# A change to a kernel

A Trainium2 kernel in raw Bass. Each change is traced through the code before it is run; then its result is given, and at the end why.

## The inputs

From the reference program:

~~~python
D_MODEL = 1024
BATCH = 1
SEQ = 512
DEPTH = 1
CHUNK = 64
N_MEM = 256
EPS = 1e-6
ROPE_THETA = 10000.0
NEG = -1e30
A_HEADS = 4
A_DK = 64
A_DV = 2 * A_DK
A_QK_W = A_HEADS * 2 * A_DK
A_WIDTH = A_HEADS * A_DV
Q_BLOCK = 128
B_HEADS = 8
B_DH = 64
B_WIDTH = B_HEADS * B_DH
B_LEFT_CHUNKS = 8
B_MAX_REL = 256
X_HEADS = 4
X_DH = D_MODEL // X_HEADS
D_FF = -(-(8 * D_MODEL) // (3 * 256)) * 256
OFF_QA = 0
OFF_KA = OFF_QA + A_QK_W
OFF_VA = OFF_KA + A_QK_W
OFF_QB = OFF_VA + A_WIDTH
OFF_KB = OFF_QB + B_WIDTH
OFF_VB = OFF_KB + B_WIDTH
OFF_GA = OFF_VB + B_WIDTH
OFF_GB = OFF_GA + D_MODEL
IN_COLS = OFF_GB + D_MODEL
GRID_W = 64
CTX_LEN = 256
D_HYENA = 512
D_GLA = D_MODEL - D_HYENA
GLA_HEADS = 4
GLA_DK = D_GLA // 2
GLA_DV = D_GLA
GLA_HEAD_DK = GLA_DK // GLA_HEADS
GLA_HEAD_DV = GLA_DV // GLA_HEADS
GATE_RANK = 16
GATE_NORMALIZER = 16.0
GLA_CHUNK = 64
SHORT_CONV = 3
FILTER_EMB = 33
FILTER_BANDS = (FILTER_EMB - 1) // 2
FILTER_HIDDEN = 64
FAST_DECAY_PCT = 0.3
def setup_inputs(seed=0):
    out = dict(first_inputs(seed))
    for name, value in second_inputs(seed + 1).items():
        if name != "x":
            out[name + "_2"] = value
    return out
def setup_inputs(seed=0):
    import zlib
    import numpy as np
    out = dict(_drawn_inputs(seed))
    spreads = {}
    factors = {'lam_k1': 3.595,
     'lam_q2': 3.807,
     'rel_bias': 8.0,
     'norm_cross_g': 8.0,
     'norm_mem_g': 6.595,
     'ctx_2': 3.68,
     'c_ctx_2': 4.791,
     'conv_b_2': 3.777,
     'gk_b_fwd_2': 8.0,
     'gk_w_bwd_2': 3.787,
     'gk_b_bwd_2': 8.0,
     'gla_norm_2': 8.0,
     'norm_ffn_g': 5.65,
     'norm_mlp_2': 3.799}
    for name, (base, spread) in spreads.items():
        noise = np.random.default_rng([zlib.crc32(name.encode()), seed]).standard_normal(out[name].shape)
        drawn = base * np.exp(spread * noise) if base else spread * noise
        out[name] = __import__('jax').numpy.asarray(drawn.astype(out[name].dtype))
    for name, factor in factors.items():
        out[name] = (out[name] * factor).astype(out[name].dtype)
    return out
~~~

## The kernel

This version passes the check below. Parts that the changes do not touch are left out, as marked.

~~~python
import collections
from contextlib import ExitStack
import concourse.bass as bass
import numpy as np
from concourse import mybir
ALU = mybir.AluOpType
ACT = mybir.ActivationFunctionType
AX = mybir.AxisListType
F32 = mybir.dt.float32
F32R = mybir.dt.float32r
P = 128
D = 1024
DT = D // P
S = 512
ST = S // P
MEM = 256
EPS = 1e-6
# ... lines 18 to 20 left out
A_HEADS, A_DK = 4, 64
B_HEADS, B_DH = 8, 64
# ... lines 23 to 30 left out
HT = D_HY // P
G_HEADS = 4
# ... lines 33 to 36 left out
EMB, HID = 33, 64
# ... lines 38 to 49 left out
SLOTS = 3
ADA = (("v", 4), ("v", 5), ("p", 0), ("v", 6), ("v", 7), ("p", 1), ("v", 8), ("v", 9), ("p", 2), ("v", 10), ("v", 11), ("p", 3))
ADA_USES = (("p", 2, 8), ("p", 5, 14), ("s", 0, 17), ("p", 8, 20), ("p", 11, 26), ("s", 1, 29))
SLAB_KT = 8
# ... lines 54 to 72 left out
        self.slot, self.turn = u % SLOTS, u // SLOTS
# ... lines 74 to 76 left out
        self.eng, self.sem, self.n = eng, sem, 0
# ... lines 78 to 82 left out
    def step(self, ins):
        self.mark(ins)
        self.settle()
def build(nc, t, out):
    ctx = ExitStack()
    with ctx:
# ... lines 89 to 96 left out
        def sem(name):
            return ctx.enter_context(nc.semaphore(name))
        raw = [place(f"raw{i}", [P, SLAB_KT, P]) for i in range(SLOTS)]
        WH = [place(f"WH{i}", [P, SLAB_KT, P], F32R) for i in range(SLOTS)]
        WL = [place(f"WL{i}", [P, SLAB_KT, P], F32R) for i in range(SLOTS)]
# ... lines 102 to 104 left out
        hH = place("hH", [P, DT, S], F32R)
        hL = place("hL", [P, DT, S], F32R)
        r_at = top[0]
        r = place("r", [P, S])
        acc = place("acc", [P, S])
        tmp = [place(f"tmp{i}", [P, S]) for i in range(4)]
        ident = place("ident", [P, P])
        ones = place("ones", [P, P])
        vec = place("vec", [P, VECS])
        cS = place("cS", [P, DT, 2])
        mod = place("mod", [P, 48, 2])
        gain = place("gain", [P, 4, DT])
# ... lines 117 to 119 left out
        tok_r = place("tok_r", [P, 12])
        head_r4 = place("head_r4", [P, G_HEADS, ST])
        nrm = place("nrm", [P, HT])
# ... lines 123 to 231 left out
        yH = hz("yH", 0, [P, DT, S], F32R)
        yL = hz("yL", 16, [P, DT, S], F32R)
# ... lines 234 to 236 left out
        ps = ctx.enter_context(nc.psum_tensor("ps", [P, 8, S], F32))
        def bank(i, n=S, m=P):
# ... lines 239 to 297 left out
        st = {s_.name: s_ for s_ in stages}
# ... lines 299 to 307 left out
        at = {(un.stage.name, un.i): un for un in U_}
        outs, in_bank, made = 0, {}, collections.Counter()
        parts = [Stage("sa", HT, 2, None), Stage("sb", HT, 2, None, (1, 2, 0))]
        for un in U_:
# ... lines 312 to 337 left out
        unit_done = sem("unit_done")
        bank_free = sem("bank_free")
        res = {n: sem("res_" + n) for n in
# ... lines 341 to 346 left out
        vec_t, x_t, x_sq, x_c, x_acc, stat_sum, stat_v, stat_r = (
# ... lines 348 to 359 left out
        scored, maxed, exped, normed, turned, kept, pv_done = (
# ... lines 361 to 368 left out
        gate_in, gate_h, gate_ok = (sem("gate_" + n) for n in ("in", "high", "ok"))
# ... lines 370 to 374 left out
        res_sq = {n: sem("square_" + n) for n in ("out", "co", "dn2", "wo", "m2_3")}
        md_t, md_h, md_ok = (sem(n) for n in ("md_t", "md_h", "md_ok"))
        g_mm, g_y, g_ln, g_cum, g_ex, g_arg, g_qk, g_done = (
# ... lines 378 to 392 stand in the diff
            c = VEC_AT[name]
            return vec[:, c + i:c + i + 1]
        A_ITEMS, B_ITEMS, C_ITEMS = A_HEADS * ST, B_HEADS * ST, X_HEADS * ST
# ... lines 396 to 414 left out
        QUERY_PIECES = (4, 3, 4, 3, 4, 3, 3, 4, 4, 4, 4)
        def cross_some(s_):
            if s_ >= len(QUERY_PIECES):
                return []
            lo = sum(QUERY_PIECES[:s_])
            found = collections.OrderedDict()
            for n in range(lo, lo + QUERY_PIECES[s_]):
                found.setdefault(at["cq", 3 + n // DT], []).append(n % DT)
            return list(found.items())
        def cross_ended(s_):
            return [un for un, some in (cross_some(s_) if s_ >= 0 else []) if some[-1] == DT - 1]
        FILL = [(at[name, i], p) for name, i in WEAVE for p in ((0, 1) if name == "hyp" else (None,))]
        KEND_STEP, STATE_STEP, FB_STEP = (2, 3, 4, 5), (6, 8, 10, 11), (12, 15)
        O_STEP, HEAD_STEP, TURN_STEP = (14, 19), (16, 17, 21, 23), (17, 17, 18, 18)
        O_BANK = (2, 5, 2, 3)
        PAIR_STEP = [1 + FILL.index((at["uu", HT + k], None)) for k in range(HT)]
# ... lines 431 to 436 stand in the diff
            return ((at["uu", HT + k].bank, at["uu", HT + k + 2].bank), (at["uu", k].bank, at["uu", k + 2].bank))
        block = ctx.enter_context(nc.Block())
        def fetch_ada(eng, n, tiles):
            at_col = ADA[n][1] * S
            for k in tiles:
# ... lines 442 to 444 left out
        def _(sp):
            sp.dma_start(ident[:], t["k_square"][0]).then_inc(tok_in, 16)
            sp.dma_start(gain_rows[:], t["norm_mix_g"].rearrange("a (n p) -> (a n) p", p=P)).then_inc(tok_in, 16)
            def load_ada(n, part):
                if (n, part) == (0, 0):
                    sp.wait_ge(unit_done, first_u("gu"))
                fetch_ada(sp, n, (4 * part, 4 * part + 2))
            def load(lo, hi):
                for un in U_[lo:hi]:
                    if un.u >= SLOTS:
                        sp.wait_ge(low_done, un.u - (SLOTS - 1))
                    s_ = un.stage
                    dst = wide(raw[un.slot]) if s_.wide else raw[un.slot][:, 0:s_.kt, 0:width(s_)]
                    sp.dma_start(dst, s_.source(un.i)).then_inc(slab_in[un.slot], 16)
                    if s_.name == "gu" and 0 <= un.i - SLOTS < 4:
                        load_ada((un.i - SLOTS) // 2, (un.i - SLOTS) % 2)
            for e in range(DT // 2):
                some = slice(2 * e * P, (2 * e + 2) * P)
                sp.dma_start(tok[:, :, some], t["x"][0].rearrange("(t p) d -> p t d", p=P)[:, :, some]).then_inc(tok_q[e], 16)
# ... lines 464 to 470 left out
            for name, n in VEC_ROWS:
                c = VEC_AT[name]
                side, c = (0, c) if c < VEC_SPLIT else (1, c - VEC_SPLIT)
                src = t[name]
                while len(src.shape) > 1:
                    src = src.rearrange("a b -> (a b)") if len(src.shape) == 2 else src.rearrange("a b c -> (a b c)")
# ... lines 477 to 502 left out
        def _(pool):
            pool.memset(ones[:], 1.0).then_inc(const_in, 1)
            for un in U_:
# ... lines 506 to 516 left out
                for n, (name, i, one, two, less, both) in enumerate(UNFOLD):
                    if un is at[name, i]:
                        if n == 0:
                            pool.wait_ge(bank_free, at["sb", 3].out + 1)
                        pool.tensor_tensor(spec[:, less, :], spec[:, one, :], spec[:, two, :], ALU.subtract).then_inc(const_in, 1)
                        pool.wait_ge(const_in, CONSTS_IN + 2 * n + 1)
                        pool.tensor_tensor(spec[:, both, :], spec[:, one, :], spec[:, two, :], ALU.add).then_inc(const_in, 1)
# ... lines 524 to 531 left out
        def _(act):
            own = Own(act, own_a)
            def high(u):
                if u >= len(U_):
                    return
                un = U_[u]
                act.wait_ge(slab_in[un.slot], un.turn * 16 + 16)
                if u >= SLOTS:
                    act.wait_ge(unit_done, u - SLOTS + 1)
                s_, n = un.stage, width(un.stage)
                if s_.name == "grp":
                    act.activation(quarters(WH[un.slot])[:, :, 0:3, :], three(raw[un.slot]), ACT.Copy).then_inc(high_done, 1)
# ... lines 544 to 551 stand in the diff
            def prep_tile(n0, k, dst):
                act.wait_ge(x_t, n0 + k + 1)
                act.activation(dst, bank(3 + k % 2, MEM), ACT.Copy).then_inc(x_c, 1)
            def side_square(src, squares, c, n):
                act.activation(squares[:], src, ACT.Square, accum_out=tok_r[:, c:c + 1]).then_inc(x_sq, 1)
                act.wait_ge(x_sq, n)
            def side_root(name, c):
                act.wait_ge(stat_v, stat_no[name] + 1)
                act.activation(tok_r[:, c:c + 2], tok_r[:, c:c + 2], ACT.Sqrt).then_inc(tok_rr, 1)
            def side_keep(name, dst):
                act.wait_ge(stat_sum, stat_no[name] + 1)
# ... lines 563 to 565 left out
            def stat(name, dst, n=S):
                root_table()
                act.wait_ge(stat_v, stat_no[name] + 1)
                act.activation(dst[:, 0:n], tmp[3][:, 0:n], ACT.Sqrt).then_inc(stat_r, 1)
            def squared(un, g=None, second=None):
                name, i = un.stage.name, un.i
                act.wait_ge(bank_free, un.out + 1)
                if i >= 2:
                    act.wait_ge(res[name], i if g else i - 1)
                act.activation(tmp[i % 2][:], x[:, i, :], ACT.Square).then_inc(res_sq[name], 1)
                if second:
                    act.activation(tmp[2 + i % 2][:], x[:, i, :], ACT.Square, scale=vcol(second, i)).then_inc(res_sq[name], 1)
                if g:
                    act.activation(hH[:, i, :], x[:, i, :], ACT.Identity, scale=vcol(g, i)).then_inc(res_high[name], 1)
# ... lines 580 to 629 left out
            def exp_ab(g):
# ... lines 631 to 633 left out
                if kind == "a":
                    if n >= 4:
                        act.wait_ge(turned["ab"], g - 3)
                    for c in range(2):
                        ins = act.activation(pA[n % 4][:, c, 0:nk], bank(3 + 2 * (n % 2) + c, nk), ACT.Exp,
                                             bias=tiny[:, k + c:k + c + 1], scale=A_DK ** -0.5,
                                             accum_out=tiny[:, 8 + k + c:9 + k + c])
                else:
                    ins = act.activation(pB[n % 4][:, 0:nk], pB[n % 4][:, 0:nk], ACT.Exp,
                                         bias=tiny[:, k:k + 1], scale=1.0, accum_out=tiny[:, 8 + k:9 + k])
# ... lines 644 to 792 left out
            for i in range(8):
# ... lines 794 to 802 left out
                if i == 4:
                    act.wait_ge(row_out, 16 * len(ADA_USES))
                    act.dma_start(mod_rows2[:], mod2_dram[:, :].rearrange("b (m p) -> (b m) p", p=P)).then_inc(mod_in, 16)
                    for q in range(2):
                        for e in range(2):
                            first = 32 * (2 * q + e)
                            act.dma_start(mod_rows[:, 4 * e + 2 * q:4 * e + 2 * q + 2, :],
                                          mod_dram[first:first + 2, :].rearrange("c (m p) -> m c p", p=P)).then_inc(mod_in, 16)
            def high_ab(un):
                if un.i % 2:
# ... lines 813 to 816 left out
                    ins.then_inc(ab_h, 1)
                    for j in range(2):
                        ins = act.activation(ab2[j][:], ab[j][:], ACT.Square)
                    ins.then_inc(ab_sq, 1)
            follow("dn1", high_ab)
            follow("dn2", lambda un: squared(un, second="norm_final_g"))
            def modulate(n0, shift, dh, tiles=range(DT)):
                for k in tiles:
                    act.wait_ge(md_t, DT + n0 // 2 + k + 1)
                    act.activation(dh[:, k, :], scaled(n0, k, S), ACT.Identity, bias=shift(k)).then_inc(md_h, 1)
            def context_high(tiles):
                for k in tiles:
                    act.activation(cH[:, k, :], ctxT[:, k, :], ACT.Identity, bias=mod[:, k, 1:2]).then_inc(md_h, 1)
            def keep_spec(un, dst):
                if un.i < HT - 1:
                    act.wait_ge(spec_done, (HT - 1) * "ab".index(un.stage.name[1]) + un.i + 1)
                else:
                    high(un.u + SLOTS)
                act.activation(dst, bank(un.bank), ACT.Copy).then_inc(bank_free, 1)
            shift_1 = lambda k: mod[:, k, 0:1]
# ... lines 837 to 839 left out
                keep_spec(at["sa", i], spec[:, i, :])
            act.wait_ge(stat_v, stat_no["mix2"] + 1)
            act.activation(tok_r[:, 0:8], tok_r[:, 0:8], ACT.Sqrt).then_inc(tok_rr, 1)
            keep_spec(at["sa", 3], spec[:, 3, :])
# ... lines 844 to 851 stand in the diff
                a = cum[g]
                act.wait_ge(g_y, g + 1)
                own.step(act.activation(a[:], lg[g % 2][:], ACT.Abs))
                own.step(act.activation(a[:], a[:], ACT.Exp, scale=-1.0))
                act.activation(a[:], a[:], ACT.Ln, bias=ones[:, 0:1]).then_inc(g_ln, 1)
            def exps(g):
# ... lines 858 to 861 left out
                act.activation(ex[e][:], a[:, 0:S], ACT.Exp, scale=LOG_SCALE)
                act.activation(ex[e + 1][:], a[:, 0:S], ACT.Exp, scale=-LOG_SCALE).then_inc(g_ex, 1)
# ... lines 864 to 871 left out
                act.activation(arg[g % 2][:], arg[g % 2][:], ACT.Exp, scale=LOG_SCALE).then_inc(g_ex, 1)
# ... lines 873 to 876 left out
            def conv_middle(un):
# ... lines 878 to 884 left out
                act.activation(dst, bank(un.bank), ACT.Identity, scale=vcol("conv_w_2", 12 + tile),
                               bias=vcol("conv_b_2", tile)).then_inc(conv_t, 1)
            def keep_o(j):
# ... lines 888 to 895 stand in the diff
                    for b, q in zip(banks, places):
                        act.activation(YH[:, q, :], bank(b), ACT.Copy).then_inc(y_h, 1)
            for name, i in (("ogp", 0), ("ogp", 1), ("grp", 0), ("ogp", 2), ("ogp", 3)):
                high(at[name, i].u + SLOTS)
# ... lines 900 to 904 left out
            high(at["kp", 0].u + SLOTS)
            soft(1)
            high(at["kp", 1].u + SLOTS)
# ... lines 908 to 917 left out
            for s_ in range(len(FILL) + 1):
# ... lines 919 to 938 left out
                if un is at["hyp", 3]:
                    high_Y(0)
                if un is at["uu", 1]:
                    act.wait_ge(gh_y, G_HEADS)
                    for k in range(HT):
                        act.activation(yH[:, HT + k, :], og[:, k, :], ACT.Copy).then_inc(og_h, 1)
            high_Y(1)
            follow("inv")
            act.wait_ge(x_moved, 16)
            act.dma_start(x[:], x_dram[:]).then_inc(x_moved, 16)
            for c in range(HT):
# ... lines 950 to 959 stand in the diff
                    act.wait_ge(fin_t, un.i - 1)
                act.activation(tmp[2 + un.i % 2][:], x[:, un.i, :], ACT.Identity, scale=vcol("norm_final_2", un.i)).then_inc(fin_h, 1)
            def hidden_high(q):
                def one(un):
                    act.wait_ge(bank_free, un.out + 1)
                    act.activation(mH[q % 2][:, un.i, :], tmp[un.i % 3][:], ACT.Square).then_inc(m_high, 1)
                return one
            for name, q in (("m1_0", 0), ("m1_1", 1), ("m2_0", 0), ("m1_2", 2), ("m2_1", 1), ("m1_3", 3),
                            ("m2_2", 2), ("m2_3", 3)):
                if name == "m2_3":
                    root_table()
# ... lines 971 to 977 stand in the diff
        @block.tensor
        def _(pe):
            def prep_tile(src, tiles, n0, k):
                if k >= 2:
                    pe.wait_ge(x_c, n0 + k - 1)
                for i in range(tiles):
                    ins = pe.transpose(ps[:, 3 + k % 2, i * P:(i + 1) * P], src[:, i, k * P:(k + 1) * P], ident[:])
                ins.then_inc(x_t, 1)
            def stat(done):
                pe.wait_ge(res[done], DT)
                pe.matmul(bank(7), ones[:], acc[:], start=True, stop=False)
                pe.wait_ge(res_sq[done], DT)
                pe.matmul(bank(7), ones[:], tmp[1][:], start=False, stop=True).then_inc(stat_sum, 1)
            def token_sums(src, c0, b=7):
                for tt in range(ST):
                    ins = pe.matmul(ps[:, b, c0 + tt:c0 + tt + 1], src[:, tt * P:(tt + 1) * P], ones[:, 0:1],
                                    start=True, stop=True, skip_group_check=True)
                return ins
            def spread(b, c0, n=ST):
                for tt in range(n):
                    ins = pe.transpose(ps[:, b, tt * P:(tt + 1) * P], tok_r[:, c0 + tt:c0 + tt + 1].to_broadcast([P, P]), ident[:])
                return ins
# ... lines 1000 to 1023 left out
            def begin(un):
                pe.wait_ge(low_done, un.u + 1)
                if un.free:
                    pe.wait_ge(bank_free, un.free)
# ... lines 1028 to 1034 left out
            def opening(name, rh, rl, order, ready, group, high_first=None):
                first = [at[name, j] for j in range(group)]
# ... lines 1037 to 1052 left out
            def after_opening(name, rh, rl, order, ready, group=1, high_first=None):
                opening(name, rh, rl, order, ready, group, high_first)
                units(name, rh, rl, S, group)
            def tiles(n0=0, n=DT):
                return [(n0 + k + 1, k) for k in range(n)]
            def units(name, rh, rl, n=S, lo=0, hi=None):
                for i in range(lo, st[name].n if hi is None else hi):
                    unit(at[name, i], rh, rl, n)
# ... lines 1061 to 1067 left out
            def keep_busy(b, n):
                for _ in range(n):
                    pe.matmul(ps[:, b, 0:P], ones[:], ones[:], start=True, stop=True)
# ... lines 1071 to 1190 left out
            def turn_ab(m):
# ... lines 1192 to 1195 left out
                src = pA[n % 4][:, 0, :] if kind == "a" else pB[n % 4][:]
# ... lines 1197 to 1356 left out
            def filter_mm(i):
# ... lines 1358 to 1361 left out
                for e in range(2):
                    w, src = (fw[:, i, :], fh[(i - 1) % 2][0:HID, :]) if i else (fw[0:EMB, 0, :], zT[:])
# ... lines 1364 to 1608 left out
            def inverse(e, q, c):
# ... lines 1610 to 1614 left out
                if c == 3:
                    ins.then_inc(unit_done, 1)
# ... lines 1617 to 1624 left out
            wo = [at["wo", i] for i in range(3)]
            def attention_half(un):
                begin(un)
                for c in range(HT):
                    pe.wait_ge(y2_ok, c + 1)
                    piece(un, yH, yL, [HT + c], c, DT)
            attention_half(wo[0])
            spread(7, 0).then_inc(rr_mm, 1)
            pe.wait_ge(bank_free, first_out("wo"))
            for c in range(HT):
                for tt in range(HT):
                    ins = pe.transpose(ps[:, 3 + c, tt * P:(tt + 1) * P], yt[:, tt, c * P:(c + 1) * P], ident[:])
                ins.then_inc(yt_mm, 1)
            attention_half(wo[1])
            attention_half(wo[2])
            for c in range(HT):
# ... lines 1641 to 1660 stand in the diff
                    after_opening(name, mH[q % 2], mL[q % 2], tiles(DT * q), res["m1"])
                else:
                    opening(name, mH[1], mL[1], tiles(DT * q), res["m1"], 1)
                    for i in range(1, DT):
                        unit(at[name, i], mH[1], mL[1])
                        turn_final(i - 1)
            pe.wait_ge(res["m2_3"], DT - 1)
            token_sums(acc, 0).then_inc(stat_sum, 1)
            pe.wait_ge(res_sq["m2_3"], DT)
            token_sums(tmp[1], 0, 5).then_inc(stat_sum, 1)
            turn_final(DT - 1)
        @block.vector
        def _(dve):
            own = Own(dve, own_v)
            def taken(un):
                dve.wait_ge(bank_free, un.out + 1)
            def each(name, one, lo=0, hi=None):
                for i in range(lo, st[name].n if hi is None else hi):
                    one(at[name, i])
            def stat(name, n=S, sum_bank=7):
                dve.wait_ge(stat_sum, stat_no[name] + 1)
                own.step(dve.tensor_scalar(tmp[3][:, 0:n], bank(sum_bank, n), 1.0 / D, EPS, ALU.mult, ALU.add))
                dve.reciprocal(tmp[3][:, 0:n], tmp[3][:, 0:n]).then_inc(stat_v, 1)
# ... lines 1684 to 1734 left out
            def times_r(dst, rr=r, n=S):
                def one(un):
# ... lines 1737 to 1768 left out
            def max_ab(g):
# ... lines 1770 to 1777 left out
                else:
                    if n >= 4:
                        dve.wait_ge(turned["ab"], g - 3)
                    own.step(dve.tensor_tensor_reduce(
                        out=pB[n % 4][:, 0:nk], in0=bank(3 + n % 3, nk), in1=bias_t[:, h, 0:nk][:, ::-1],
                        scale=float(B_DH) ** -0.5, scalar=-3.0e38, op0=ALU.add, op1=ALU.max,
# ... lines 1784 to 1807 left out
            def y_low(k):
                src, yh, yl = (qA, yaH, yaL) if k < 4 else (qB, ybH, ybL)
# ... lines 1810 to 1812 left out
            for g in range(STEPS):
# ... lines 1814 to 1828 left out
                if HEAD_STEPS[0] <= g < HEAD_STEPS[0] + 4 * A_HEADS:
                    h, c = (g - HEAD_STEPS[0]) // 4, (g - HEAD_STEPS[0]) % 4
                    some = tmp[h][:, c * P:(c + 1) * P]
# ... lines 1832 to 1851 left out
            def side_stat(c, n):
                dve.wait_ge(x_sq, n)
                own.step(dve.tensor_scalar(tok_r[:, c:c + 2], tok_r[:, c:c + 2], 1.0 / D, EPS, ALU.mult, ALU.add))
                dve.reciprocal(tok_r[:, c:c + 2], tok_r[:, c:c + 2]).then_inc(stat_v, 1)
            for k in range(DT):
                for j in range(2):
                    un = at["up", 2 * k + j]
                    dve.wait_ge(unit_done, un.u + 1)
                    dve.wait_ge(sig_done, 2 * k + j + 1)
                    dve.tensor_tensor(tmp[2 * j][:], bank(un.bank), gates[:, j * DT + k, :], ALU.mult).then_inc(bank_free, 1)
                    taken(un)
# ... lines 1863 to 1866 left out
                if k == 5:
                    side_stat(8, 10)
                dve.wait_ge(sum_ok, k + 1)
                dve.wait_ge(mg_high, k + 1)
# ... lines 1871 to 1877 stand in the diff
                    xm = x[:, un.i, :]
                    dve.wait_ge(unit_done, un.u + 1)
                    if scale is None:
                        dve.tensor_tensor(xm, bank(un.bank), xm, ALU.add).then_inc(bank_free, 1)
                    else:
                        dve.scalar_tensor_tensor(xm, bank(un.bank), scale(un.i), xm, ALU.mult, ALU.add).then_inc(bank_free, 1)
                    taken(un)
                    if ahead:
                        ahead(un.i)
                    if not squares:
                        if after:
                            after(un.i)
                        return
                    if un.i == DT - 1 and not g:
                        if after:
                            after(un.i)
                        return
                    if g:
                        dve.wait_ge(res_high[done], un.i + 1)
                        low(xm, vcol(g, un.i), hH[:, un.i, :], hL[:, un.i, :]).then_inc(res[done], 1)
                        if un.i < DT - 1:
                            dve.wait_ge(res_sq[done], un.i + 1)
                            own.settle()
                            own.mark(dve.tensor_tensor(acc[:], acc[:], tmp[un.i % 2][:], ALU.add))
                        return
                    dve.wait_ge(res_sq[done], (2 if second else 1) * (un.i + 1))
                    if second:
                        own.mark(dve.tensor_tensor(acc2[:], acc2[:], tmp[2 + un.i % 2][:], ALU.add))
                    dve.tensor_tensor(acc[:], acc[:], tmp[un.i % 2][:], ALU.add).then_inc(res[done], 1)
# ... lines 1907 to 1913 stand in the diff
            each("mk", one, 0, 3)
            stat("cross")
            each("mk", one, 3)
            for e in range(2):
                values("mv", 9 + e, [(vc[:, tt, e * S:(e + 1) * S], None, tok_r[:, 8 + tt:9 + tt], True) for tt in range(2)], 4 * e)
            dve.wait_ge(stat_r, stat_no["cross"] + 1)
# ... lines 1920 to 1999 left out
            def filter_rows(un_i):
# ... lines 2001 to 2013 left out
                dve.wait_ge(ab_h, tt + 1)
                for j in range(2):
                    ins = rest(ab[j][:], abH[:, j, tt, :], abL[:, j, tt, :])
                ins.then_inc(ab_l, 1)
                dve.wait_ge(ab_l, tt + 1)
                dve.wait_ge(ab_sq, tt + 1)
                own.step(dve.tensor_tensor(nsum[:], nsum[:], ab2[0][:], ALU.add))
                dve.tensor_tensor(nsum[:], nsum[:], ab2[1][:], ALU.add).then_inc(nsum_ok, 1)
                dve.wait_ge(nsum_ok, tt + 1)
# ... lines 2023 to 2027 left out
            for c in range(2):
                dve.tensor_tensor(mod[:, 0:16, c].rearrange("p (b e m) -> p e b m", e=2, m=2),
                                  ps[:, 5, c * 16:(c + 1) * 16].rearrange("p (e b m) -> p e b m", e=2, m=2),
                                  b_ada[:, 0:16].rearrange("p (b e m) -> p e b m", e=2, m=2), ALU.add)
            dve.tensor_tensor(mod[:, 16:48, 0], ps[:, 5, 32:64], b_ada[:, 16:48], ALU.add).then_inc(mod_ok, 1)
            dve.wait_ge(mod_ok, 1)
            for c, (name, m, col) in enumerate((("norm_mix_2", 8, 0), ("norm_mix_2", 8, 1), ("norm_mlp_2", 32, 0))):
                own.mark(dve.scalar_tensor_tensor(gain[:, c, :], mod[:, m:m + DT, col], 1.0,
# ... lines 2036 to 2038 left out
            own.step(dve.tensor_tensor(gain[:, 3, :], gain[:, 0, :], vec[:, c:c + DT], ALU.mult))
            own.step(dve.memset(acc2[:], 0.0))
            def filter_norm(un_i):
# ... lines 2042 to 2048 stand in the diff
                    for k in (2 * un_i, 2 * un_i + 1):
                        dve.scalar_tensor_tensor(ctxT[:, k, :], ctxT[:, k, :], gain[:, 1, k:k + 1], rc[:],
                                                 ALU.mult, ALU.mult).then_inc(md_t, 1)
            dve.wait_ge(stat_r, stat_no["ctx"] + 1)
            residual("dn2", done="dn2", second="norm_final_g", after=beside_norms)
            dve.wait_ge(stat_sum, stat_no["mix2_early"] + 1)
            own.mark(dve.tensor_scalar(tok_r[:, 0:4], ps[:, 7, 0:4], 1.0 / D, EPS, ALU.mult, ALU.add))
            own.step(dve.tensor_scalar(tok_r[:, 4:8], ps[:, 7, 4:8], 1.0 / D, None, ALU.mult))
            dve.wait_ge(stat_sum, stat_no["mix2"] + 1)
            own.mark(dve.scalar_tensor_tensor(tok_r[:, 0:4], ps[:, 4, 0:4], 1.0 / D, tok_r[:, 0:4], ALU.mult, ALU.add))
            own.step(dve.scalar_tensor_tensor(tok_r[:, 4:8], ps[:, 4, 4:8], 1.0 / D, tok_r[:, 4:8], ALU.mult, ALU.add))
            own.step(dve.reciprocal(tok_r[:, 0:4], tok_r[:, 0:4]))
# ... lines 2061 to 2063 left out
            dve.tensor_tensor(tok_r[:, 4:8], tok_r[:, 4:8], tok_r[:, 0:4], ALU.mult).then_inc(stat_v, 2)
            dve.wait_ge(rr_mm, 1)
            def modulate(n0, which, shift):
                for k in range(DT + 1):
                    if k < DT:
                        if n0 + k >= 3:
                            dve.wait_ge(md_ok, n0 + k - 2)
                        if n0 == 0 and k in (3, 4):
                            dve.wait_ge(bank_free, at["sb", k - 2].out + 1)
                        dve.scalar_tensor_tensor(scaled(n0, k, S), x[:, k, :], gain[:, which, k:k + 1], bank(6),
                                                 ALU.mult, ALU.mult).then_inc(md_t, 1)
                    if k >= 1:
                        q = k - 1
                        dve.wait_ge(md_h, n0 + k)
                        dve.scalar_tensor_tensor(hL[:, q, :], scaled(n0, q, S), shift(q), hH[:, q, :].bitcast(F32),
                                                 ALU.add, ALU.subtract).then_inc(md_ok, 1)
                dve.wait_ge(md_ok, n0 + DT)
# ... lines 2081 to 2110 left out
            def gate_in_(g):
                dve.wait_ge(g_mm, g + 1)
                bias = vcol("gk_b_fwd_2" if g < 2 else "gk_b_bwd_2", g % 2)
# ... lines 2114 to 2117 left out
            def sums(g):
# ... lines 2119 to 2215 left out
            def norm_heads(j):
                pair = head_r4[:, 2 * j:2 * j + 2, :]
                for h in (2 * j, 2 * j + 1):
                    dve.wait_ge(o_sq, h + 1)
# ... lines 2220 to 2227 stand in the diff
                                      head_r4[:, h, :, None].to_broadcast([P, ST, P]), ALU.mult).then_inc(gh_scaled, 1)
            def gate_head(h):
                dve.wait_ge(gh_turned, h + 1)
                dve.scalar_tensor_tensor(og[:, h, :], bank(7), vcol("gla_norm_2"), og[:, h, :], ALU.mult, ALU.mult).then_inc(gh_y, 1)
# ... lines 2232 to 2239 left out
            def product(k):
# ... lines 2241 to 2243 left out
                dve.wait_ge(unit_done, re_un.u + 1)
# ... lines 2245 to 2249 left out
                dve.wait_ge(unit_done, im_un.u + 1)
                own.step(dve.tensor_tensor(im[:], us, kr, ALU.mult))
                own.step(dve.tensor_tensor(us, us, ks, ALU.mult))
                dve.tensor_tensor(us if k >= 2 else re[:], re[:], us, ALU.subtract).then_inc(bank_free, 1)
# ... lines 2254 to 2291 left out
            for k in range(HT):
                dve.wait_ge(og_h, k + 1)
                dve.tensor_tensor(yL[:, HT + k, :], og[:, k, :], yH[:, HT + k, :].bitcast(F32), ALU.subtract).then_inc(y2_ok, 1)
            for e in range(2):
# ... lines 2296 to 2302 stand in the diff
                dve.wait_ge(yc_h, c + 1)
                dve.tensor_tensor(yL[:, c, :], tmp[2 + c % 2][:], yH[:, c, :].bitcast(F32), ALU.subtract).then_inc(y2_ok, 1)
            for c in range(HT):
                if c >= 2:
# ... lines 2307 to 2310 left out
                own.step(dve.scalar_tensor_tensor(by_token(tmp[1][:]), bank(3 + c).rearrange("p (e j m) -> p j m e", e=2, j=2),
                                                  nrm[:, c:c + 1], by_token(wk[:, c, :]), ALU.mult, ALU.add))
# ... lines 2313 to 2318 left out
            dve.wait_ge(rr_mm, 2)
# ... lines 2320 to 2322 left out
                rescale(k)
            def rescale_ahead(i):
                if i + 5 < DT:
                    rescale(i + 5)
# ... lines 2327 to 2340 stand in the diff
                    dve.wait_ge(unit_done, un.u + 1)
                    dve.tensor_scalar(tmp[i % 3][:], bank(un.bank), 0.0, None, ALU.max).then_inc(bank_free, 1)
                    taken(un)
                    own.step(dve.tensor_tensor(tmp[3][:], tmp[i % 3][:], tmp[i % 3][:], ALU.mult))
                    dve.wait_ge(m_high, DT * q + i + 1)
                    rest(tmp[3][:], mH[q % 2][:, i, :], mL[q % 2][:, i, :]).then_inc(res["m1"], 1)
                    dve.wait_ge(res["m1"], DT * q + i + 1)
            for name, q in (("m1_0", 0), ("m1_1", 1), ("m2_0", 0), ("m1_2", 2), ("m2_1", 1), ("m1_3", 3),
# ... lines 2349 to 2351 left out
                else:
                    residual(name, lambda i: mod[:, 40 + i, 0:1], squares=(q == 3),
                             done="m2_3" if q == 3 else None,
                             after=(lambda i: keep_final(i - 1) if i else None) if q == 3 else None)
            dve.wait_ge(stat_sum, stat_no["fin2_early"] + 1)
            own.step(dve.tensor_scalar(tiny[:, 0:4], ps[:, 7, 0:4], 1.0 / D, EPS, ALU.mult, ALU.add))
            dve.wait_ge(stat_sum, stat_no["fin2"] + 1)
# ... lines 2359 to 2365 stand in the diff
def tables():
    i = np.arange(P)
    swap_m = np.zeros((P, P))
    swap_m[i ^ 32, i] = 1
# ... lines 2370 to 2376 left out
    tt = np.arange(S)
# ... lines 2378 to 2384 left out
    for c, m in enumerate((cos_m, sin_m)):
        for i in range(4):
            for q in range(2):
                some = in_halves[(2 * (i // 2) + q) * P:(2 * (i // 2) + q + 1) * P]
                spectrum[c, :, 2 * i + q, :] = m[some, i % 2 * P:(i % 2 + 1) * P]
    inverse = np.zeros((2, P, 8, P))
    for e in range(2):
        for j in range(2):
            some = tt[256 * j + e:256 * (j + 1):2]
# ... lines 2394 to 2435 left out
~~~

## The check

Each version is built for the chip and then run in the instruction-level simulator with its race detector on. The run must end, and the outputs must be finite and agree with the reference within bounds. A version can fail by a data race, a semaphore race, a deadlock, NaN or inf, wrong values, a read of memory that it has not written, or a refusal by the build. The simulator fills memory that was never written with NaN and refuses most reads of bytes that still belong to an earlier tile.

## Change 1, to the kernel above

~~~diff
--- before.py
+++ after.py
@@ -378,15 +378,16 @@
             sem("gla_" + n) for n in ("mm", "y", "ln", "cum", "ex", "arg", "qk", "done"))
         kend_mm, kend_kept, state_mm, state_ok, fb_mm, att_ok, o_mm, o_sq = (
             sem(n) for n in ("kend_mm", "kend_kept", "state_mm", "state_ok", "fb_mm", "att_ok", "o_mm", "o_sq"))
-        gh_v, gh_r, gh_scaled, gh_turned, gh_y = (sem("gla_head_" + n) for n in ("v", "r", "scaled", "turned", "y"))
+        gh_scaled, gh_turned, gh_y = (sem("gla_head_" + n) for n in ("scaled", "turned", "y"))
         f_mm, f_arg, f_sin, f_out = (sem("filt_" + n) for n in ("mm", "arg", "sin", "out"))
-        ab_done, ab_sq, ab_h, ab_l, nsum_ok, nrm_mm, nrm_v, nrm_r = (
-            sem(n) for n in ("ab_done", "ab_sq", "ab_h", "ab_l", "nsum_ok", "nrm_mm", "nrm_v", "nrm_r"))
+        ab_done, ab_sq, ab_h, ab_l, nsum_ok, nrm_mm, norm_v, norm_r = (
+            sem(n) for n in ("ab_done", "ab_sq", "ab_h", "ab_l", "nsum_ok", "nrm_mm", "norm_v", "norm_r"))
         x_moved, conv_t, tok_rr, rr_mm = (sem(n) for n in ("x_moved", "conv_t", "tok_rr", "rr_mm"))
         w_ok, wt_mm, wt_h, wt_l, y_t, y_h, y_l, yt_mm, y2_ok = (
             sem(n) for n in ("w_ok", "wt_mm", "wt_h", "wt_l", "y_t", "y_h", "y_l", "yt_mm", "y2_ok"))
         fin_h, fin_t, fin_c, fin_out = (sem(n) for n in ("fin_h", "fin_t", "fin_c", "fin_out"))
         fin_dve, fin_act = sem("fin_scaled_dve"), sem("fin_scaled_act")
+        half_done, half_kept = sem("half_done"), sem("half_kept")
         STATS = ["x", "mem", "cross", "ffn", "ctx", "mix2_early", "mix2", "mlp2_early", "mlp2", "fin2_early", "fin2"]
         stat_no = {n: i for i, n in enumerate(STATS)}
         def vcol(name, i=0):
@@ -431,6 +432,9 @@
         def ended_at(s_):
             un, part = FILL[s_ - 1] if 0 < s_ <= len(FILL) else (None, 0)
             return un if part != 0 else None
+        TH = S // 2
+        LAST = (5, 6, 7)
+        halves_of = [slice(0, TH), slice(TH, S)]
         def scaled(n0, k, n):
             return bank((7, 2, 0)[(k - 2) % 3], n) if n0 == 0 and k >= 2 else tmp[k % 3][:, 0:n]
         def folded(k):
@@ -544,8 +548,8 @@
                     return
                 act.activation(WH[un.slot][:, 0:s_.kt, 0:n], raw[un.slot][:, 0:s_.kt, 0:n],
                                ACT.Copy).then_inc(high_done, 1)
-            def follow(name, after=None, lo=0):
-                for i in range(lo, st[name].n):
+            def follow(name, after=None, lo=0, hi=None):
+                for i in range(lo, st[name].n if hi is None else hi):
                     high(at[name, i].u + SLOTS)
                     if after:
                         after(at[name, i])
@@ -844,8 +848,8 @@
             for i, some in enumerate(((0, 1), (2,), (3,), (4, 5, 6, 7))):
                 keep_spec(at["sb", i], spec[:, HT + i, :])
                 modulate(0, shift_1, hH, some)
-            act.wait_ge(nrm_v, 1)
-            act.activation(nrm[:], nrm[:], ACT.Sqrt).then_inc(nrm_r, 1)
+            act.wait_ge(norm_v, 1)
+            act.activation(nrm[:], nrm[:], ACT.Sqrt).then_inc(norm_r, 1)
             context_high(range(DT))
             follow("qp")
             def soft(g):
@@ -888,8 +892,8 @@
                 act.wait_ge(o_mm, 2 * j + 2)
                 for h in (2 * j, 2 * j + 1):
                     act.activation(o2[h % 2][:], bank(O_BANK[h]), ACT.Square).then_inc(o_sq, 1)
-                act.wait_ge(gh_v, j + 1)
-                act.activation(head_r4[:, 2 * j:2 * j + 2, :], head_r4[:, 2 * j:2 * j + 2, :], ACT.Sqrt).then_inc(gh_r, 1)
+                act.wait_ge(norm_v, j + 2)
+                act.activation(head_r4[:, 2 * j:2 * j + 2, :], head_r4[:, 2 * j:2 * j + 2, :], ACT.Sqrt).then_inc(norm_r, 1)
             def high_Y(k):
                 for c, (banks, places) in enumerate(zip(folded(k), ((k, 4 + k), (2 + k, 6 + k)))):
                     act.wait_ge(y_t, PAIRS * k + c + 1)
@@ -950,10 +954,37 @@
                 act.wait_ge(yc_ok, c + 1)
                 act.activation(yH[:, c, :], tmp[2 + c % 2][:], ACT.Copy).then_inc(yc_h, 1)
             root_table()
-            follow("wo", squared)
-            act.wait_ge(stat_v, stat_no["mlp2"] + 1)
-            act.activation(tok_r[:, 0:4], tok_r[:, 0:4], ACT.Sqrt).then_inc(tok_rr, 1)
-            modulate(16, lambda k: mod[:, 24 + k, 0:1], hH)
+            follow("wo", squared, hi=LAST[0])
+            def square_half(e, i):
+                if e == 0:
+                    act.wait_ge(half_kept, i - LAST[0] + 1)
+                else:
+                    act.wait_ge(bank_free, at["wo", i].out + 1)
+                act.wait_ge(res["wo"], {(0, 5): 4, (0, 6): 5, (0, 7): 6, (1, 5): 6, (1, 6): 6, (1, 7): 8}[e, i])
+                some = halves_of[e]
+                act.activation(tmp[i % 2][:, some], x[:, i, some], ACT.Square).then_inc(res_sq["wo"], 1)
+            def root_half(e):
+                act.wait_ge(stat_v, stat_no["mlp2_early" if e == 0 else "mlp2"] + 1)
+                act.activation(tok_r[:, 2 * e:2 * e + 2], tok_r[:, 2 * e:2 * e + 2], ACT.Sqrt).then_inc(tok_rr, 1)
+            def high_half(e, tiles):
+                for k in tiles:
+                    act.wait_ge(md_t, 2 * DT + DT * e + k + 1)
+                    act.activation(hH[:, k, halves_of[e]], scaled(16, k, S)[:, halves_of[e]], ACT.Identity,
+                                   bias=mod[:, 24 + k, 0:1]).then_inc(md_h, 1)
+            for i in LAST:
+                square_half(0, i)
+            root_half(0)
+            square_half(1, 5)
+            high(at["wo", 5].u + SLOTS)
+            high_half(0, range(0, 3))
+            square_half(1, 6)
+            high(at["wo", 6].u + SLOTS)
+            high_half(0, range(3, 6))
+            square_half(1, 7)
+            high(at["wo", 7].u + SLOTS)
+            high_half(0, range(6, DT))
+            root_half(1)
+            high_half(1, range(DT))
             def last_tile(un):
                 squared(un)
                 if un.i >= 2:
@@ -971,7 +1002,7 @@
                 follow(name, hidden_high(q) if name[1] == "1" else last_tile if q == 3 else None)
             act.wait_ge(stat_v, stat_no["fin2"] + 1)
             act.activation(tiny[:, 0:4], tiny[:, 0:4], ACT.Sqrt).then_inc(tok_rr, 1)
-            act.wait_ge(tok_rr, 5)
+            act.wait_ge(tok_rr, 6)
             act.wait_ge(fin_c, DT)
             for tt in (2, 3):
                 act.activation(final[:, tt, :], final[:, tt, :], ACT.Identity, scale=tiny[:, tt:tt + 1]).then_inc(fin_act, 1)
@@ -1641,20 +1672,64 @@
                 pe.wait_ge(y2_ok, HT + c + 1)
                 for un in wo:
                     piece(un, yH, yL, [c], HT + c, DT)
-            units("wo", yH, yL, S, 3)
-            pe.wait_ge(res["wo"], DT - 1)
-            token_sums(acc, 0).then_inc(stat_sum, 1)
-            keep_busy(4, 3)
-            pe.wait_ge(res_sq["wo"], DT)
-            token_sums(tmp[1], 0, 5).then_inc(stat_sum, 1)
-            keep_busy(4, 3)
-            pe.wait_ge(tok_rr, 4)
-            spread(6, 0).then_inc(rr_mm, 1)
-            keep_busy(4, 6)
+            units("wo", yH, yL, S, 3, LAST[0])
+            def half_passes(un, rh, rl, e, some):
+                for n in some:
+                    w, a = ((WH, rh), (WH, rl), (WL, rh))[n]
+                    for q in range(DT):
+                        ins = pe.matmul(ps[:, un.bank, halves_of[e]], w[un.slot][:, q, :], a[:, q, halves_of[e]],
+                                        start=(n == 0 and q == 0), stop=(n == 2 and q == DT - 1))
+                if 2 in some:
+                    ins.then_inc(unit_done if e else half_done, 1)
+            def half_sums(e, sums, squares):
+                pe.wait_ge(res["wo"], sums)
+                pe.wait_ge(res_sq["wo"], squares)
+                for tt in (2 * e, 2 * e + 1):
+                    for n, src in enumerate((acc, tmp[1])):
+                        ins = pe.matmul(ps[:, 7, tt:tt + 1], src[:, tt * P:(tt + 1) * P], ones[:, 0:1],
+                                        start=(n == 0), stop=(n == 1), skip_group_check=True)
+                ins.then_inc(stat_sum, 1)
+            def half_spread(e):
+                pe.wait_ge(tok_rr, 4 + e)
+                for tt in (2 * e, 2 * e + 1):
+                    ins = pe.transpose(ps[:, 6, tt * P:(tt + 1) * P], tok_r[:, tt:tt + 1].to_broadcast([P, P]), ident[:])
+                ins.then_inc(rr_mm, 1)
+            for i in LAST:
+                begin(at["wo", i])
+                half_passes(at["wo", i], yH, yL, 0, (0, 1, 2))
+            half_passes(at["wo", 5], yH, yL, 1, (0, 1))
+            half_sums(0, 7, 8)
+            half_passes(at["wo", 5], yH, yL, 1, (2,))
+            half_spread(0)
+            for i in (6, 7):
+                half_passes(at["wo", i], yH, yL, 1, (0, 1, 2))
+            def half_tiles(un, e, tiles):
+                for q in tiles:
+                    pe.wait_ge(md_ok, 2 * DT + DT * e + q + 1)
+                    for n, (w, a) in enumerate(((WH, hH), (WH, hL), (WL, hH))):
+                        ins = pe.matmul(ps[:, un.bank, halves_of[e]], w[un.slot][:, q, :], a[:, q, halves_of[e]],
+                                        start=(n == 0 and q == 0), stop=(n == 2 and q == DT - 1))
+                if e and tiles[-1] == DT - 1:
+                    ins.then_inc(unit_done, 1)
+            def hidden_halves():
+                first = [at["m1_0", j] for j in range(3)]
+                begin(first[0])
+                half_tiles(first[0], 0, range(0, 6))
+                half_sums(1, 9, 11)
+                half_tiles(first[0], 0, range(6, DT))
+                begin(first[1])
+                half_tiles(first[1], 0, range(0, 4))
+                half_spread(1)
+                half_tiles(first[1], 0, range(4, DT))
+                begin(first[2])
+                half_tiles(first[2], 0, range(DT))
+                for un in first:
+                    half_tiles(un, 1, range(DT))
             for name, q in (("m1_0", 0), ("m1_1", 1), ("m2_0", 0), ("m1_2", 2), ("m2_1", 1), ("m1_3", 3),
                             ("m2_2", 2), ("m2_3", 3)):
                 if name == "m1_0":
-                    after_opening(name, hH, hL, tiles(2 * DT), md_ok, 2, (md_h, 2 * DT + 1))
+                    hidden_halves()
+                    units(name, hH, hL, S, 3)
                 elif name[1] == "1":
                     units(name, hH, hL)
                 elif q < 3:
@@ -1871,7 +1946,7 @@
                 rest(both, mgH[:, k, :], mgL[:, k, :]).then_inc(res["up"], 1)
                 dve.wait_ge(res["up"], k + 1)
             memory_tile(DT - 1)
-            def residual(name, scale=None, g=None, squares=True, done=None, second=None, after=None, ahead=None):
+            def residual(name, scale=None, g=None, squares=True, done=None, second=None, after=None, ahead=None, hi=None):
                 if squares:
                     own.step(dve.memset(acc[:], 0.0))
                 def one(un):
@@ -1907,7 +1982,7 @@
                     dve.wait_ge(res[done], un.i + 1)
                     if after:
                         after(un.i)
-                each(name, one)
+                each(name, one, 0, hi)
             residual("out", g="norm_cross_g", done="out")
             dve.wait_ge(stat_r, stat_no["mem"] + 1)
             one = times_r(lambda i: kc[:, i, :], rm, MEM)
@@ -2042,7 +2117,7 @@
                 if un_i == 3:
                     dve.wait_ge(nrm_mm, 1)
                     own.step(dve.tensor_scalar(nrm[:], ps[:, 5, 0:HT], 0.5, EPS, ALU.mult, ALU.add))
-                    dve.reciprocal(nrm[:], nrm[:]).then_inc(nrm_v, 1)
+                    dve.reciprocal(nrm[:], nrm[:]).then_inc(norm_v, 1)
             def beside_norms(un_i):
                 filter_norm(un_i)
                 if un_i < 4:
@@ -2220,8 +2295,8 @@
                     own.mark(dve.tensor_reduce(head_r4[:, h, :], o2[h % 2][:].rearrange("p (b c) -> p b c", c=P), AX.X, ALU.add))
                 own.settle()
                 own.step(dve.tensor_scalar(pair, pair, 1.0 / P, EPS, ALU.mult, ALU.add))
-                dve.reciprocal(pair, pair).then_inc(gh_v, 1)
-                dve.wait_ge(gh_r, j + 1)
+                dve.reciprocal(pair, pair).then_inc(norm_v, 1)
+                dve.wait_ge(norm_r, j + 2)
                 for h in (2 * j, 2 * j + 1):
                     dve.tensor_tensor(oT[h % 2][:].rearrange("p (b c) -> p b c", c=P),
                                       bank(O_BANK[h]).rearrange("p (b c) -> p b c", c=P),
@@ -2296,7 +2371,7 @@
                 dve.wait_ge(unit_done, at["inv", e].u + 1)
                 dve.tensor_copy(yt[:, 2 * e, :], bank(5 + e))
                 dve.tensor_copy(yt[:, 2 * e + 1, :], bank(3 + e)).then_inc(bank_free, 1)
-            dve.wait_ge(nrm_r, 1)
+            dve.wait_ge(norm_r, 1)
             def by_token(a):
                 return a.rearrange("p (j m e) -> p j m e", j=2, e=2)
             def low_half(c):
@@ -2327,14 +2402,67 @@
                 if i + 5 >= DT - 1:
                     own.settle()
             own.settle()
-            residual("wo", lambda i: mod[:, 16 + i, 0:1], done="wo", ahead=rescale_ahead)
-            dve.wait_ge(stat_sum, stat_no["mlp2_early"] + 1)
-            own.step(dve.tensor_scalar(tok_r[:, 0:4], ps[:, 7, 0:4], 1.0 / D, EPS, ALU.mult, ALU.add))
-            dve.wait_ge(stat_sum, stat_no["mlp2"] + 1)
-            own.step(dve.scalar_tensor_tensor(tok_r[:, 0:4], ps[:, 5, 0:4], 1.0 / D, tok_r[:, 0:4], ALU.mult, ALU.add))
-            dve.reciprocal(tok_r[:, 0:4], tok_r[:, 0:4]).then_inc(stat_v, 2)
+            residual("wo", lambda i: mod[:, 16 + i, 0:1], done="wo", ahead=rescale_ahead, hi=LAST[0])
+            def kept_half(e, i):
+                un, xm = at["wo", i], x[:, i, halves_of[e]]
+                if e == 0:
+                    dve.wait_ge(half_done, i - LAST[0] + 1)
+                else:
+                    dve.wait_ge(unit_done, un.u + 1)
+                ins = dve.scalar_tensor_tensor(xm, ps[:, un.bank, halves_of[e]], mod[:, 16 + i, 0:1], xm, ALU.mult, ALU.add)
+                if e == 0:
+                    ins.then_inc(half_kept, 1)
+                    dve.wait_ge(half_kept, i - LAST[0] + 1)
+                else:
+                    ins.then_inc(bank_free, 1)
+                    taken(un)
+            def added_half(e, i):
+                n = 2 * e + i - LAST[0] + 1
+                dve.wait_ge(res_sq["wo"], 5 + 3 * e + i - LAST[0] + 1)
+                some = halves_of[e]
+                dve.tensor_tensor(acc[:, some], acc[:, some], tmp[i % 2][:, some], ALU.add).then_inc(res["wo"], 1)
+                dve.wait_ge(res["wo"], 5 + n)
+            def root_of_half(e):
+                c = slice(2 * e, 2 * e + 2)
+                dve.wait_ge(stat_sum, stat_no["mlp2" if e else "mlp2_early"] + 1)
+                own.step(dve.tensor_scalar(tok_r[:, c], ps[:, 7, c], 1.0 / D, EPS, ALU.mult, ALU.add))
+                dve.reciprocal(tok_r[:, c], tok_r[:, c]).then_inc(stat_v, 1)
+            def scaled_half(e, k):
+                n = 2 * DT + DT * e + k
+                dve.wait_ge(md_ok, n - 2)
+                dve.scalar_tensor_tensor(scaled(16, k, S)[:, halves_of[e]], x[:, k, halves_of[e]], gain[:, 2, k:k + 1],
+                                         ps[:, 6, halves_of[e]], ALU.mult, ALU.mult).then_inc(md_t, 1)
+            def low_half_of(e, k):
+                dve.wait_ge(md_h, 2 * DT + DT * e + k + 1)
+                dve.scalar_tensor_tensor(hL[:, k, halves_of[e]], scaled(16, k, S)[:, halves_of[e]], mod[:, 24 + k, 0:1],
+                                         hH[:, k, halves_of[e]].bitcast(F32), ALU.add, ALU.subtract).then_inc(md_ok, 1)
+            for i in LAST:
+                kept_half(0, i)
+                if i < LAST[2]:
+                    added_half(0, i)
+            root_of_half(0)
+            kept_half(1, 5)
             dve.wait_ge(rr_mm, 3)
-            modulate(16, 2, lambda k: mod[:, 24 + k, 0:1])
+            scaled_half(0, 0)
+            added_half(1, 5)
+            for k in range(1, DT + 1):
+                if k == 3:
+                    kept_half(1, 6)
+                if k < DT:
+                    scaled_half(0, k)
+                if k == 3:
+                    added_half(1, 6)
+                low_half_of(0, k - 1)
+                if k == 6:
+                    kept_half(1, 7)
+            root_of_half(1)
+            dve.wait_ge(rr_mm, 4)
+            for k in range(DT + 1):
+                if k < DT:
+                    scaled_half(1, k)
+                if k:
+                    low_half_of(1, k - 1)
+            dve.wait_ge(md_ok, 4 * DT)
             def hidden(q):
                 for i in range(DT):
                     un = at[f"m1_{q}", i]
@@ -2359,7 +2487,7 @@
             own.step(dve.scalar_tensor_tensor(tiny[:, 0:4], ps[:, 5, 0:4], 1.0 / D, tiny[:, 0:4], ALU.mult, ALU.add))
             dve.reciprocal(tiny[:, 0:4], tiny[:, 0:4]).then_inc(stat_v, 2)
             keep_final(DT - 1)
-            dve.wait_ge(tok_rr, 5)
+            dve.wait_ge(tok_rr, 6)
             dve.wait_ge(fin_c, DT)
             for tt in (0, 1):
                 dve.tensor_scalar(final[:, tt, :], final[:, tt, :], tiny[:, tt:tt + 1], None, ALU.mult).then_inc(fin_dve, 1)
~~~

### Trace

1. Hunks in order.
- 378: `gh_v, gh_r, nrm_v, nrm_r` merge into `norm_v, norm_r`; `half_done, half_kept` are added.
- 431: `TH = 256`, `LAST = (5, 6, 7)`, `halves_of`.
- 544: `follow` gains `hi`.
- 844, 888, 2042, 2220, 2296: renamed semaphores; head waits move from `j + 1` to `j + 2`.
- 950: ACT handles `wo` tiles 5 to 7, the roots and `hH` by halves; touches `tmp[0..2]`, `tok_r[:, 0:4]`, `res_sq["wo"]`, `md_h`.
- 971, 2359: `tok_rr` wait goes from 5 to 6.
- 1641: PE runs `wo` 5 to 7 and `m1_0` 0 to 2 by column halves; banks `un.bank`, 7, 6.
- 1871, 1907: `residual` gains `hi`.
- 2327: DVE half versions; reads `ps[:, un.bank, half]`, banks 7 and 6.

2. Do the merged semaphores stay unambiguous? `norm_v` is incremented only by DVE: `filter_norm` gives 1, `norm_heads(0)` 2, `norm_heads(1)` 3. ACT waits 1, then 2, 3. `norm_r` is incremented only by ACT: the `nrm` Sqrt gives 1, the head Sqrts 2, 3; DVE waits `j + 2`, and later 1, already met. The Trainium skill, "PSUM — Partial Sum Buffer", states that the ScalarE and VectorE queues are strict FIFO; each count names one producer.

3. Semaphore totals. `unit_done`: half 1 of `wo` 5, 6, 7 increments in order, then half 1 of `m1_0` 0, 1, 2, so `un.u + 1` keeps its meaning. `tok_rr`: 3 before, `root_half` gives 4 and 5, the final Sqrt 6, as waited. `rr_mm`: 2 before, `half_spread` gives 3 and 4. `stat_sum`: two increments, as before. `stat_v`: the old `+2` becomes two `+1`, reaching 8 and 9, which `root_half` waits for. `md_t`, `md_h`, `md_ok`: the old waits were `md_t` at `DT + 8 + k + 1` and `md_h` at `16 + k`, so all stand at 16; the new waits use `16 + 8e + k + 1` and end at 32 = `4 * DT`. The counts agree.

4. `res["wo"]` and `res_sq["wo"]`. The residual leaves both at 5. `added_half(0,5)`: n = 1, waits `res_sq` 6, gives 6. `(0,6)`: waits 7, gives 7. `(1,5)`: n = 3, waits 9, gives 8. `(1,6)`: n = 4, waits 10, gives 9. ACT squares give 6, 7, 8 for half 0 and 9, 10, 11 for half 1. `half_sums(0, 7, 8)` and `half_sums(1, 9, 11)` match; tile 7 comes through `tmp[1]`. The reuse of `tmp`: `(0,7)` overwrites `tmp[1]` half 0 after `res` 6, the add of tile 5; `(1,7)` after 8; `(1,5)` follows 4 (tile 3), `(1,6)` follows 5 (tile 4). All closed by the table in `square_half`.

5. Does `scaled(16, k, S)` = `tmp[k % 3]` clobber a live square? `scaled_half(0, 1)` writes `tmp[1]` half 0 after `rr_mm` 3, which follows `half_sums(0)` through `stat_sum`, `stat_v`, `tok_rr`. Half 1 follows `rr_mm` 4 in the same way. Rotation by 3 is held by `dve.wait_ge(md_ok, n - 2)`: k = 3 waits 17, the low of tile 0.

6. Is there a wait cycle? `begin(wo 5..7)` needs three slabs at once; `SLOTS = 3`, as in the existing `wo[0..2]` group. `half_sums(0)` needs `kept_half(0, i)` and the squares, all fed by `half_done` 1 to 3. `begin(first[0])` needs `high(at["wo",5].u + 3)`, which waits `unit_done` of `wo` 5, given before `half_spread(0)`. `half_tiles(first[0], 0, 0..5)` needs `md_ok` 17 to 22; DVE's `kept_half(1,6)` and `(1,7)` need PE passes issued earlier. `half_sums(1)` needs `res` 9 (k = 3) and `square_half(1,7)`, which follows `kept_half(1,7)` at k = 6, ahead of `md_ok` 23. `begin(first[1])` needs `high(wo6 + 3)`, already issued. `half_spread(1)` needs `root_of_half(1)` after `low_half_of(0,7)`, fed by `high_half(0, 6..7)`. No cycle shows. The lines that increment `low_done` are left out.

7. Accumulation flags. The `start=True` of half 1 clears the written-bits of the bank after that bank's half 0 group has stopped; the data stays. In `half_sums` each column group of two matmuls finishes before the next `start`. The interleaved `half_sums` and `half_spread` target banks 7 and 6; the assignment of `un.bank` is left out. Values hold on the printed lines.

8. Do PE and DVE meet in one bank of a `wo` unit? PE issues half 0 of units 5, 6, 7, then at once `half_passes(at["wo", 5], yH, yL, 1, (0, 1))`, which writes `ps[:, un.bank, 256:512]` of unit 5. `half_passes` has no wait. DVE's `kept_half(0, 5)` waits `half_done` 1 and reads `ps[:, un.bank, 0:256]` of the same bank, all 128 partitions. The PE waits in between are `begin(wo 6)` and `begin(wo 7)`: `low_done` and `bank_free` at `un.free`. `kept_half(0, 5)` increments `half_kept`, not `bank_free`, and `bank_free` counts from units up to 4 come before it in DVE order. PE never waits on `half_kept`. The first PE wait behind the read is `res["wo"]` 7 in `half_sums(0)`, issued after the 16 matmuls. The same skill page states that two engines in one bank and quadrant collide even on disjoint columns. The read and the write are unordered, unless the unseen `low_done` increments lie behind the read; the new DVE block contains none.

9. The other units. Half 1 of unit 6 follows `res` 7, given after `kept_half(0,6)`. Unit 7 follows `res_sq` 8, given after `half_kept` 3. Only unit 5 is open.

10. Bank 6. `half_spread(1)` writes `ps[:, 6, 256:512]` after `tok_rr` 5, which follows `root_of_half(1)`, placed on DVE after every `scaled_half(0, k)` and after waits on `md_h` 24; the half 0 reads are done. `half_spread(0)` overwrites bank 6 after `tok_rr` 4, behind the DVE's earlier uses. Bank 7: `half_sums(1)` writes columns 2, 3 after `res` 9, later than `root_of_half(0)`. `half_sums(0)` follows `res` 7, as the old sums did.

11. Removed waits. The old `opening` waited on `md_h` and `md_ok`; `half_tiles` waits `md_ok` per tile. `hH`, `hL` half writes are ordered by `md_t`, `md_h`. The increment of `kept_half` is waited for before ACT and DVE read `x`. `hidden(0)` reads the `m1_0` banks after `unit_done`, once both halves are written. Operands: one PSUM input per DVE instruction, 256 fp32 columns per matmul, all legal.

12. Weighing. Counts, deadlock and values close. One pair stays unordered on every schedule: DVE's read of half 0 of the `wo` 5 bank against PE's half 1 matmuls into that bank. In time, two half-units of matmuls (48) separate them, so an actual overlap is not certain, and the bytes are disjoint; a detector that judges ordering per bank reports it, one that judges bytes would let it pass. The forecast is a PSUM bank conflict reported as a data race, with a pass as the second outcome.

Verdict before the run: it fails with a data race (chance of passing: 35 in 100).

### Result

The version failed with a data race.

~~~text
PsumBankConflict: PSUM bank conflict (core 0): PE WRITE(ps) and the earlier DVE READ(ps) both use PSUM bank 2, partitions 0-31, and nothing orders them: the earlier instruction is DVE instruction #1111 and engine PE is only synchronized with DVE instructions through #1109.
Prior Instruction I-14399 : DVE TensorScalarPtr wait:S[half_done]>=1 out=[dt.float32@x_58_set+2560:[[4096, 128], [1, 256]]] in=[dt.float32@ps_set+1024:[[4096, 128], [1, 256]], dt.float32@mod_71_set+42:[[96, 128], [1, 1]], dt.float32@x_58_set+2560:[[4096, 128], [1, 256]]] op0=AluOpType.mult reverse0=False op1=AluOpType.add reverse1=False apply_transpose=False is_tensor_scalar_addr=False is_scalar_tensor_tensor=True is_tensor_tensor_scan=False negate_second_output=False  update:S[half_kept]++1
Current Instruction I-10059 :  PE Matmult out=[dt.float32@ps_set+1280:[[4096, 128], [1, 256]]] in=[dt.float32r@yH_233_set+256:[[4096, 128], [1, 256]], dt.float32r@WH2_54_set:[[1024, 128], [1, 128]]] start_tensor_calc=True stop_tensor_calc=False tile_size=(128, 128) tile_position=(0, 0) 
~~~

## Trying a fix

Step 8 found this fault. The earlier DVE read, which waits for `half_done` >= 1, is `kept_half(0, 5)` at `ps_set+1024`; the PE write at `ps_set+1280` is the half 1 pass of unit 5, both in bank 2. A repair must hold PE until `half_kept` reaches 1.

~~~diff
--- before.py
+++ after.py
@@ -1698,4 +1698,5 @@
                 begin(at["wo", i])
                 half_passes(at["wo", i], yH, yL, 0, (0, 1, 2))
+            pe.wait_ge(half_kept, 1)
             half_passes(at["wo", 5], yH, yL, 1, (0, 1))
             half_sums(0, 7, 8)
~~~

The new wait puts the DVE read of unit 5's half 0 before the half 1 matmuls. It adds no increment, and `kept_half(0, 5)` needs only `half_done` 1 and earlier DVE work, so no cycle arises. Units 6 and 7 are already held by `res["wo"]` 7 and `res_sq["wo"]` 8. What remains is code after the old stop: the bank assignment of `m1_0` is left out, so a second conflict in banks 6 or 7 stays possible. Chance of passing: 85 in 100.

The patched version passed the check.

The check runs in the simulator; the patched version was not run on a chip. The wait on `half_kept` orders exactly the pair that the message names. "A repair must hold PE until `half_kept` reaches 1" is too narrow: putting half 1 of unit 5 into another bank would also keep the two apart. The order need not come from a wait on `half_kept` itself either: with `half_sums(0, 7, 8)` issued before those matmuls, its wait for `res["wo"]` 7, which is given after the read, would order the pair.

## Why change 1 failed

The rule is in the Trainium skill, "PSUM — Partial Sum Buffer": two engines must be ordered per bank and quadrant, even on disjoint columns. In the kernel before the change, DVE read a `wo` bank only after `unit_done`, and a wait on `bank_free` held the next writer.

On a chip, an overlap would raise `PSUM_COLLISION` and can corrupt the read; whether the timing overlaps there is not run.

The trace in hindsight. Step 8 decided it; its 16 matmuls and the 48 of step 12 recount correctly.

In step 4, the 4 and 5 given for `(1,5)` and `(1,6)` are the counts that the reuse of `tmp` needs. The table in `square_half` waits for 6 in both cases, which includes them, so the closure holds.

The failing run settles two doubts: the left-out `low_done` increments of step 8 do not order the pair, and the detector judges by bank, which step 12 left open. Steps 6 and 7 rested on left-out lines (`low_done`, `un.bank`). The patched version ran to its end with values within bounds, so no deadlock and no second fault showed there. The trace named no second fault.

To carry over. When a matmul output is split into column halves of one PSUM bank and the first half is read early, check that a wait, direct or through other counts, puts that read before PE's write of the second half, or that the second half goes to another bank.
